# A change to a kernel

A Trainium2 kernel in Tile. Each change is traced through the code before it is run; then its result is given, and at the end why.

## The inputs

From the reference program:

~~~python
D_MODEL = 1024
BATCH = 1
SEQ = 1024
DEPTH = 1
POOL_WINDOWS = (2, 4, 8, 16)
N_POOL_GROUPS = len(POOL_WINDOWS)
POOL_WIDTH = D_MODEL
POOL_GROUP = POOL_WIDTH // N_POOL_GROUPS
HEAD_DIM = 64
N_Q_HEADS = D_MODEL // HEAD_DIM
N_KV_HEADS = 2
GQA_GROUP = N_Q_HEADS // N_KV_HEADS
WINDOW = 128
BLOCK = 128
ROPE_DIM = HEAD_DIM // 4
ROPE_THETA = 500000.0
Q_WIDTH = N_Q_HEADS * HEAD_DIM
KV_WIDTH = N_KV_HEADS * HEAD_DIM
D_FF = 2816
CONV_WIDTH = 3
EPS = 1e-6
IN_WIDTH = POOL_WIDTH + Q_WIDTH + 2 * KV_WIDTH + 2 * D_MODEL
DEPTH_2 = 2
CTX_LEN = 256
GRID_W = 64
Q_BLOCK = 128
ROPE_THETA_2 = 10000.0
NORM_EPS = 1e-6
N_MIXERS = 2
GQA_HEADS = 16
GQA_KV_HEADS = 4
GQA_GROUP_2 = GQA_HEADS // GQA_KV_HEADS
GQA_HEAD_DIM = 64
GQA_WIDTH = GQA_HEADS * GQA_HEAD_DIM
GQA_KV_WIDTH = GQA_KV_HEADS * GQA_HEAD_DIM
GQA_IN_COLS = 2 * GQA_KV_WIDTH + 2 * GQA_WIDTH
GQA_CTX_COLS = 2 * GQA_KV_WIDTH
MLA_HEADS = 16
MLA_NOPE = 64
MLA_ROPE = 32
MLA_V = 64
MLA_Q_LORA = 384
def setup_inputs(seed=0):
    out = dict(first_inputs(seed))
    for name, value in second_inputs(seed + 1).items():
        if name != "x":
            out[name + "_2"] = value
    return out
def setup_inputs(seed=0):
    import zlib
    import numpy as np
    out = dict(_drawn_inputs(seed))
    spreads = {}
    factors = {'b_gate': 2.956,
     'q_norm': 8.0,
     'k_norm': 8.0,
     'sinks': 8.0,
     'conv_b': 4.179,
     'ctx_2': 8.0,
     'c_ctx_2': 4.734,
     'l0_b_mod_2': 8.0,
     'l0_norm_2': 8.0,
     'l0_q_norm_2': 8.0,
     'l0_k_norm_2': 8.0,
     'l1_b_mod_2': 8.0,
     'l1_norm_2': 8.0,
     'l1_kv_a_norm_2': 8.0,
     'l1_q_a_norm_2': 8.0,
     'l1_w_q_b_2': 5.495,
     'l1_q_norm_2': 8.0,
     'l1_k_nope_norm_2': 8.0,
     'l1_k_rope_norm_2': 8.0}
    for name, (base, spread) in spreads.items():
        noise = np.random.default_rng([zlib.crc32(name.encode()), seed]).standard_normal(out[name].shape)
        drawn = base * np.exp(spread * noise) if base else spread * noise
        out[name] = __import__('jax').numpy.asarray(drawn.astype(out[name].dtype))
    for name, factor in factors.items():
        out[name] = (out[name] * factor).astype(out[name].dtype)
    return out
~~~

## The kernel

This version passes the check below. Parts that the changes do not touch are left out, as marked.

~~~python
from contextlib import ExitStack, nullcontext
import concourse.bass as bass
import concourse.tile as tile
from concourse import mybir
from concourse.masks import make_identity
F32 = mybir.dt.float32
F32R = mybir.dt.float32r
BF16 = mybir.dt.bfloat16
I32 = mybir.dt.int32
AF = mybir.ActivationFunctionType
ALU = mybir.AluOpType
AX = mybir.AxisListType
PSUM = bass.MemoryType.PSUM
DRAM = bass.MemoryType.DRAM
P = 128
D = 1024
S = 1024
L = 256
KD = D // P
EPS = 1e-6
NEG = -1.0e30
FF = 2816
# ... lines 23 to 30 stand in the diff
    ("n1", 8), ("b1q", 64), ("b1k", 64), ("sink", 16), ("bgate", 16), ("pscale", 8),
    ("n2", 8), ("cw", 132), ("cb", 44), ("l0n", 8), ("l0b", 24), ("l1n", 8), ("l1b", 24),
]
SMALL2 = [
    ("l0q", 64), ("l0qp", 64), ("l0k", 64), ("l0kp", 64),
]
SMALL3 = [
    ("kva", 256), ("qa", 384), ("l1q", 96), ("l1qp", 32), ("kr", 32), ("krp", 32), ("kn", 64),
]
class Unit:
    def __init__(self):
        self.pts = {}
class Kernel:
    def __init__(self, ctx, tc, I, out, dbg=None):
        self.ctx, self.tc, self.nc, self.I, self.out = ctx, tc, tc.nc, I, out
# ... lines 46 to 52 left out
    def pri(self, key):
        n = CFG[2]["pri"].get(key)
        return self.tc.high_priority(n) if n else nullcontext()
    def t(self, pool, tag, shape, dt, bufs):
        self.n += 1
        return pool.tile(list(shape), dt, tag=tag, name=f"{tag}_{self.n}", bufs=bufs)
    def w2(self, tag, bufs, n=512, dt=F32):
        return self.t(self.B, tag, (P, n), dt, bufs)
    def sm(self, n, dt=F32):
        return self.t(self.SM, f"sm{n}", (P, n), dt, 24 if n <= 8 else 8)
    def ps(self, tag, dt=F32, shape=(P, 512)):
        return self.t(self.G, tag, shape, dt, self.gbufs[tag])
    def dram(self, name, shape, dt=F32):
        return self.DR.tile(list(shape), dt, tag=name, name=name, bufs=1)
    def load(self, dst, src):
        with self.tc.issue_after(self.pin.ins) if self.pin else nullcontext():
            return self.nc.sync.dma_start(dst, src)
    def store(self, dst, src, key):
        queue = self.nc.gpsimd if key in CFG[2]["sq"] else self.nc.sync
# ... lines 72 to 75 left out
    def split(self, hi, lo, src):
        self.nc.scalar.copy(hi, src)
        self.nc.vector.tensor_tensor(lo, src, hi.bitcast(F32), op=ALU.subtract)
    def high(self, e, hi, src):
        if e == "A":
            self.nc.scalar.copy(hi, src)
        else:
            self.engine(e).tensor_scalar(hi, src, 1.0, 1.0, ALU.mult, ALU.mult)
    def engine(self, e):
        return self.nc.gpsimd if e == "P" else self.nc.vector
    def load_w(self, src, n, tag="w"):
        with self.pri("w"):
            return self.load_w_(src, n, tag)
    def load_w_(self, src, n, tag="w"):
# ... lines 90 to 93 left out
        hi = self.t(pool, tag + "h", (P, size), F32R, nh)
        lo = self.t(pool, tag + "l", (P, size), F32R, nh)
# ... lines 96 to 98 left out
        eng = nc.gpsimd if self.wlo and self.nw % self.wlo == 0 else nc.vector
        eng.tensor_tensor(lo[:, :n], raw[:, :n], hi[:, :n].bitcast(F32), op=ALU.subtract)
        return hi, lo
    def load_wk(self, src, K, width, tag="w"):
        per = self.wb[tag][0] // width
        out = []
        for k0 in range(0, K, per):
            kk = min(per, K - k0)
            hi, lo = self.load_w(src[:, k0 * width:(k0 + kk) * width], kk * width, tag)
# ... lines 108 to 116 left out
    def proj_fm(self, w, x, evac, order, K=KD, tag="GF", wtag="w"):
# ... lines 118 to 180 left out
    def norm_apply_(self, rb, xs, n, outs, scale, shift=None, step=512, spare=()):
        nc = self.nc
        tag, bufs = self.nh
        for c in range(0, n, step):
            cs = slice(c, min(n, c + step))
            for k in range(KD):
                hi, lo = (a[:, cs] for a in outs(k))
                h = self.w2(tag, bufs)[:, :cs.stop - c]
                nc.vector.scalar_tensor_tensor(h, xs(k)[:, cs], scale(k), rb[:, cs], ALU.mult, ALU.mult)
                if shift is None:
                    nc.scalar.copy(hi, h)
                    eng = nc.gpsimd if k in spare else nc.vector
# ... lines 193 to 203 left out
        for nm, w in parts:
            self.so[nm] = tile_[:, o:o + w]
            o += w
    def setup(self):
        nc, tc, ctx = self.nc, self.tc, self.ctx
# ... lines 209 to 216 left out
        self.identr = c([P, P], F32R, "identr")
# ... lines 218 to 227 left out
    def transpose_blocks(self, src, dst, tag, evac="act"):
        nc = self.nc
        for g0 in range(0, len(src), 4):
            g = min(4, len(src) - g0)
            pt = self.ps(tag, F32R)
            for i in range(g):
                nc.tensor.transpose(pt[:, i * P:(i + 1) * P], src[g0 + i], self.identr)
            s = pt[:, :g * P].bitcast(F32)
            d = dst[g0 // 4]
            if len(d.shape) == 3:
                s = s.rearrange("p (g j) -> p g j", g=g)
            if evac == "act":
                nc.scalar.copy(d, s)
            else:
                nc.vector.tensor_copy(d, s)
    def rope_tables_b1(self):
        nc, I = self.nc, self.I
# ... lines 245 to 259 left out
        parts = (6.28125, 0.00193500518798828125, 3.019915981956753e-07)
        half_pi, lim = 1.5707963705062866, 3.1415925
        for i, quarter in enumerate((0.0, 0.25)):
# ... lines 263 to 278 left out
    def head_norm(self, ps, nh, d, post, tag="q"):
# ... lines 280 to 289 left out
    def partial_rope_b1(self, qn, gain, t0, nh):
        nc = self.nc
        qg = self.w2("qa", 2)[:, :2 * nh * 64]
# ... lines 293 to 301 left out
        for a0, a1 in ((0, 8), (8, 0)):
# ... lines 303 to 309 left out
    def block1(self):
        nc, tc, I = self.nc, self.tc, self.I
# ... lines 312 to 320 left out
        self.T = op("T1", "right")
# ... lines 322 to 327 left out
        K = [[self.t(self.KV, f"K{kv}{p}", (P, S), F32R, 1) for p in range(2)] for kv in range(2)]
        V = [self.t(self.KV, f"V{kv}", (P, 8, 64), F32, 1) for kv in range(2)]
# ... lines 330 to 338 left out
        def make_h(rb, xs):
            H = [(self.t(self.H, "h", (P, 512), F32R, 16), self.t(self.H, "h", (P, 512), F32R, 16))
# ... lines 341 to 345 left out
        X = [x_first(k) for k in range(KD)]
        H = make_h(self.norm_stats(lambda k: X[k], 512, "GX"), lambda k: X[k])
        self.rope_tables_b1()
        for c in range(2):
# ... lines 350 to 367 left out
            for i, (ch, u) in enumerate(units):
                q1 = stage.pop(i)()
# ... lines 370 to 372 left out
                for j in range(2):
                    t = 2 * u + j
                    back = self.window_front(ch, 4 * c + t, q1[:, 4 * j:4 * j + 4], K[ch // 2], V[ch // 2])
# ... lines 376 to 387 left out
            if c == 0:
                X = {}
# ... lines 390 to 393 left out
                H = make_h(rb, xs)
# ... lines 395 to 399 left out
    def advance(self, gens, n):
        while gens and n:
            try:
                next(gens[0])
                n -= 1
            except StopIteration:
                gens.pop(0)
    def out_b1(self):
# ... lines 408 to 410 left out
        Y = {}
# ... lines 412 to 436 left out
        nc, I = self.nc, self.I
# ... lines 438 to 464 left out
        nc, tc, I = self.nc, self.tc, self.I
# ... lines 466 to 468 left out
        T = op("T2", "right")
# ... lines 470 to 475 left out
        tiles = {}
# ... lines 477 to 532 left out
    def keys_b1(self, c, xtm, K, V):
        nc = self.nc
        w = self.load_wk(self.I["w_kv"], KD, 256, "v")
        for t0 in (4 * c, 4 * c + 2):
# ... lines 537 to 539 left out
            kc = self.w2("qb", 2)[:, :256]
            nc.scalar.copy(kc.rearrange("p (t c) -> p t c", t=2), pv[:, :, 0:128])
            kn = self.head_norm(kc, 4, 64, 1.0)
            kg = self.partial_rope_b1(kn, self.so["b1k"], t0, 2)
# ... lines 544 to 553 left out
    def queries_b1(self, xtm, w, t0):
# ... lines 555 to 557 left out
        qg = self.partial_rope_b1(qn, self.so["b1q"], t0, 4)
        hl = self.t(self.T, "qs", (P, 8, 2, 64), F32R, 2)
        self.split(hl[:, :, 0, :], hl[:, :, 1, :], qg.rearrange("p (h j) -> p h j", h=8))
        def rest():
            q1 = self.t(self.T, "q1", (P, 8, P), F32R, 2)
# ... lines 563 to 567 left out
    def pool_branch(self, c, g, xfm, carry, before):
        nc, I = self.nc, self.I
        win = WINDOWS[g]
        ph, us, sums, tps = [], [], [], []
# ... lines 572 to 583 left out
        def window_sums(j):
            cur = us[j]
            sh = 1
            while sh < win:
                nx = self.t(self.T, "u", (P, 528), F32, 4)
                lo = 2 * sh - 1
# ... lines 590 to 633 left out
    def attn_gate(self, c, g, xfm, bt):
        nc = self.nc
        tas = []
        def evac(m, _, ps):
            ta = self.w2("tp", 4)
            nc.scalar.activation(ta, ps, AF.Tanh, bias=self.bg2[:, 8 + m:9 + m], scale=0.5)
            tas.append(ta)
# ... lines 641 to 650 left out
    def window_front(self, ch, n, q1, K, V):
        with self.pri("wf"):
            return self.window_front_(ch, n, q1, K, V)
    def window_front_(self, ch, n, q1, K, V):
# ... lines 655 to 658 left out
        for hp in range(2):
            ps = self.ps("GS")
            for j in range(2):
                for part in range(2):
                    self.score = nc.tensor.matmul(ps[:, j * 256:(j + 1) * 256], lhsT=q1[:, 2 * hp + j],
                                                  rhs=K[part][:, k0 * P:k0 * P + 256], start=part == 0,
                                                  stop=part == 1)
            nc.vector.tensor_tensor(p[:, 2 * hp:2 * hp + 2, :], ps.rearrange("p (h j) -> p h j", h=2),
                                    mk.unsqueeze(1).to_broadcast([P, 2, 256]), op=ALU.add)
        nm = self.sm(4)
        nc.vector.tensor_reduce(nm, p, axis=AX.X, op=ALU.max, negate=True)
        nm2 = self.sm(4)
        nc.vector.tensor_tensor(nm2, nm, self.nsink[:, 4 * ch:4 * ch + 4], op=ALU.min)
        es = self.sm(4)
        nc.vector.tensor_tensor(es, nm2, self.so["sink"][:, 4 * ch:4 * ch + 4], op=ALU.add)
        es2 = self.sm(4)
        nc.scalar.activation(es2, es, AF.Exp)
        sums = self.sm(4)
        for h in range(4):
            nc.scalar.activation(p[:, h], p[:, h], AF.Exp, bias=nm2[:, h:h + 1], accum_out=sums[:, h:h + 1])
        tot = self.sm(4)
        nc.vector.tensor_tensor(tot, sums, es2, op=ALU.add)
        rs = self.sm(4)
# ... lines 682 to 686 left out
        def back(bt, blk):
            po = self.ps("GO")
            order = (0, 2, 1, 3)
            for kt in kts:
                tp = self.ps("GX")
                for j, h in enumerate(order):
                    nc.tensor.transpose(tp[:, j * P:(j + 1) * P], p[:, h, kt * P:(kt + 1) * P], self.ident)
                pt = self.t(self.T, "pt", (P, 512), F32, 3)
                nc.scalar.copy(pt, tp)
                for a in range(2):
                    nc.tensor.matmul(po[64 * a:64 * a + 64, 0:256], lhsT=V[:, k0 + kt],
# ... lines 698 to 747 stand in the diff
        sums = self.t(self.T, "sums", (P, 2, 16), F32, 2)
        self.nc.gpsimd.memset(sums, 0.0)
        return sums
    def attn_select(self):
        nc = self.nc
        e = self.t(self.T, "rt", (16, 2, P), F32, 1)[:, 0, 0:8]
        nc.vector.tensor_tensor(e, self.ident[0:16, 0:8], self.ident[0:16, 8:16], op=ALU.add)
        self.sel = self.t(self.T, "sel", (16, 4, 2, 64), F32R, 1)
        for a in range(2):
            nc.vector.tensor_copy(self.sel[:, :, a], e.rearrange("c (m a) -> c m a", a=2)[:, :, a:a + 1]
                                  .to_broadcast([16, 4, 64]))
    def attn_finish(self, sums, order, o, y):
        nc = self.nc
        tot = self.sm(16)
        nc.vector.tensor_tensor(tot, sums[:, 0], sums[:, 1], op=ALU.add)
        rs = self.sm(16)
        nc.vector.reciprocal(rs, tot)
        hl = self.t(self.T, "rhl", (P, 2, 2, 4, 2), F32R, 1)
        src = rs.rearrange(order, a=2, i=2)
        nc.vector.tensor_scalar(hl[:, :, 0], src, 0.5, None, ALU.mult)
        nc.vector.scalar_tensor_tensor(hl[:, :, 1], src, 0.5, hl[:, :, 0].bitcast(F32), ALU.mult, ALU.subtract)
        yield
        pt = self.ps("GX", F32R)
        for i in range(2):
            nc.tensor.transpose(pt[0:16, i * P:(i + 1) * P], hl[:, i].rearrange("p b m a -> p (b m a)"), self.identr)
        rt = self.t(self.T, "rt", (16, 2, P), F32R, 1)
        nc.scalar.copy(rt, pt[0:16, 0:256].bitcast(F32).rearrange("p (i j) -> p i j", i=2))
        yield
        for i in range(2):
            pb = self.ps("GX")
# ... lines 778 to 780 left out
            cs = slice(512 * i, 512 * i + 512)
# ... lines 782 to 784 left out
    def probs(self, u, k0, kk, js):
        with self.pri("p"):
            return self.probs_(u, k0, kk, js)
    def probs_(self, u, k0, kk, js):
        nc = self.nc
        tp = self.ps("GX")
        for i in range(kk):
            for a, j in enumerate(js):
                o = (i * len(js) + a) * P
                nc.tensor.transpose(tp[:, o:o + P], u.p[j][:, (k0 + i) * P:(k0 + i + 1) * P], self.ident)
        pt = self.t(self.T, "pt", (P, 512), F32, self.ptbufs)
        if self.how[(k0 // 4) * 2 + js[0]] == "A":
            nc.scalar.copy(pt, tp)
        else:
            nc.vector.tensor_copy(pt, tp)
        for i in range(kk):
            for a, j in enumerate(js):
                o = (i * len(js) + a) * P
                u.pts[(k0 + i, j)] = pt[:, o:o + P]
    def values(self, u):
        with self.pri("v"):
            return self.values_(u)
# ... lines 807 to 828 stand in the diff
                self.probs(bu, 0, 4, (int(o[1]),))
            elif o[0] == "b" and bu:
# ... lines 831 to 847 stand in the diff
        o = self.w2(tag, 2)
        ov = o[:, :2 * nh * d].rearrange("p (t h d) -> p t h d", t=2, h=nh)
        t2 = self.w2("qc", 1)
        tv = t2[:, :2 * nh * d].rearrange("p (t h d) -> p t h d", t=2, h=nh)
        bc = lambda a: a[:, t0:t0 + 2].unsqueeze(2).to_broadcast([P, 2, nh, a.shape[-1]])
        nc.vector.tensor_tensor(ov, qn, bc(c), op=ALU.mult)
        q = d // 4
        for a in range(4):
            b = a ^ 1
            nc.gpsimd.tensor_tensor(tv[:, :, :, a * q:(a + 1) * q], qn[:, :, :, b * q:(b + 1) * q],
# ... lines 858 to 860 left out
    def rope_gain(self, pool, cos, sin, g, gp, d, name):
# ... lines 862 to 864 left out
        bc = lambda a: a.unsqueeze(1).to_broadcast([P, 8, d])
# ... lines 866 to 868 left out
    def h_tiles(self, pool, tag, n, bufs):
        out = []
        for _ in range(KD):
            hl = self.t(pool, tag, (P, 2, n), F32R, bufs)
            out.append((hl[:, 0], hl[:, 1]))
# ... lines 874 to 877 left out
    def l0_proj(self, H0, hc, make_h1, pools):
        nc, I = self.nc, self.I
        right, left = pools
        self.K = [[self.t(right, f"k{g}{p}", (P, S), F32R, 1) for p in range(2)] for g in range(4)]
        self.Kc = [self.t(right, f"kc{g}", (P, 2, L), F32R, 1) for g in range(4)]
        self.V = self.t(right, "v", (P, 10, 4, 64), F32, 1)
        qc, qs = self.l0_tabs["q"]
        kc, ks = self.l0_tabs["k"]
        lag = []
        def keys(x, w, t0, ctx):
# ... lines 888 to 891 left out
            if ctx:
                kg = self.w2("qa", 2).rearrange("p (t h d) -> p t h d", t=2, h=4)
                nc.gpsimd.tensor_tensor(kg.rearrange("p t h d -> p (t h) d"), kv.rearrange("p t h d -> p (t h) d"),
                                        self.so["l0k"].unsqueeze(1).to_broadcast([P, 8, 64]), op=ALU.mult)
            else:
                kg = self.axial_rope(kv, kc, ks, t0, 4, 64, "qa")
            src = kg.rearrange("p t h d -> p (t h) d")
            hls = []
            hi = self.t(self.T, "qs", (P, 8, 2, 64), F32R, self.qsbufs)
            lo = self.t(self.T, "qs", (P, 8, 2, 64), F32R, self.qsbufs)
            srcb = src.unsqueeze(2).to_broadcast([P, 8, 2, 64])
            self.split(hi, lo, srcb)
            def rest():
                for g in range(4):
                    for part, hl in enumerate((hi, lo)):
                        dst = self.Kc[g][:, part] if ctx else self.K[g][part][:, t0 * P:(t0 + 2) * P]
                        self.transpose_blocks([hl[:, t * 4 + g].rearrange("p a j -> p (a j)") for t in range(2)],
                                              [dst], "GX")
            lag.append(rest)
        def values(x, w, t0, ctx):
            ps = self.ps("GQ")
            self.pair_tm(ps, x, w, t0, 256)
            kt = 8 if ctx else t0
            pv = ps.rearrange("p (t h d) -> p t h d", t=2, h=4)
            nc.scalar.copy(self.V[:, kt:kt + 2], pv)
        def queries(g):
            def f(x, w, t0, ctx):
                ps = self.ps("GQ")
                self.pair_tm(ps, x, w, t0, 256)
                qn = self.head_norm(ps, 8, 64, 0.125)
                qv = qn.rearrange("p (t h d) -> p t h d", t=2, h=4)
                if ctx:
                    qg = self.w2("qa", 2).rearrange("p (t h d) -> p t h d", t=2, h=4)
                    nc.gpsimd.tensor_tensor(qg.rearrange("p t h d -> p (t h) d"),
                                            qv.rearrange("p t h d -> p (t h) d"),
                                            self.so["l0q"].unsqueeze(1).to_broadcast([P, 8, 64]), op=ALU.mult)
# ... lines 928 to 934 stand in the diff
                                          [q1[:, 0], q1[:, 1]], "GX")
                    t = 8 if ctx else t0
                    self.store(self.q_d[t:t + 2, g].rearrange("t p j -> p t j"), q1.bitcast(F32), "q")
                lag.append(rest)
            return f
        chunks = [("w_k", keys), ("w_v", values)] + [(("w_q", g), queries(g)) for g in range(4)]
        def src(nm):
            return I["l0_" + nm] if isinstance(nm, str) else I["l0_w_q"][nm[1]]
        def tm(units):
            w = self.load_wk(src(chunks[0][0]), KD, 256, "v")
            for i, (_, f) in enumerate(chunks):
                for j, (x, t0, ctx) in enumerate(units):
                    if j == len(units) - 1 and i + 1 < len(chunks):
                        nxt = self.load_wk(src(chunks[i + 1][0]), KD, 256, "v")
                    f(x, w, t0, ctx)
                    while len(lag) > 2:
                        lag.pop(0)()
                w = nxt
        def view(H):
            return lambda k, t: tuple(a[:, (t % 4) * P:(t % 4 + 1) * P] for a in H[k])
        def gate(c, H, fill=lambda: None):
            def evac(m, _, ps):
                n = ps.shape[-1]
# ... lines 958 to 962 left out
            for m in range(8):
                self.proj_fm(lambda m: I["l0_w_g"][m], lambda k, _: H[k], evac, [(m, (c,))], wtag="v")
                while lag:
                    lag.pop(0)()
                fill()
# ... lines 968 to 971 left out
        Y = self.h_tiles(self.HP, "hc", 256, 8)
        gen = [self.l0_ctx(Y)]
        gate(0, H0, lambda: self.advance(gen, CFG[2]["ctx"]))
        H1 = make_h1()
        self.advance(gen, 99)
        out = [self.l0_out(2, lambda k, _: Y[k], lambda: self.w2("x", 2), "GF", "v")]
        self.advance(out, CFG[2]["out"])
        u1 = [(view(H1), 4, False), (view(H1), 6, False)]
        tm(u1)
        gate(1, H1, lambda: self.advance(out, 1))
    def l0_ctx(self, Y):
# ... lines 983 to 985 left out
        def front(i):
            m, t = units[i]
            g, hp = m // 2, m % 2
            if hp == 0 and t == 0:
                self.cq = self.t(self.T, "q1", (P, 2, 512), F32R, 2)
# ... lines 991 to 996 left out
            nm = self.sm(2)
# ... lines 998 to 1000 left out
            for j in range(2):
                nc.scalar.activation(p[:, j], ps[:, j], AF.Exp, bias=nm[:, j:j + 1], accum_out=ss[:, j:j + 1])
            rs = self.sm(2)
# ... lines 1004 to 1007 left out
        def turn(i):
# ... lines 1009 to 1014 left out
            pt = self.w2("qb", 2)
            nc.scalar.copy(pt, tp)
            st[i] = pt
        def back(i):
            m, t = units[i]
            pt = st.pop(i)
            po = self.ps("GQ")[:, 0:P]
            for k in range(2):
                for j in range(2):
                    o = (2 * k + j) * P
                    nc.tensor.matmul(po[64 * j:64 * j + 64], lhsT=self.V[:, 8 + k, m // 2], rhs=pt[:, o:o + P],
                                     start=k == 0, stop=k == 1)
            if t == 0:
                self.co = self.t(self.T, "co", (P, 256), F32, 2)
            nc.vector.tensor_copy(self.co[:, t * P:(t + 1) * P], po)
            if t == 1:
                gs = self.t(self.T, "cg", (P, 256), F32, 2)
                self.load(gs, self.g_d[m, :, S:S + L])
                nc.gpsimd.tensor_tensor(gs, gs, self.co, op=ALU.mult)
                self.split(*Y[m], gs)
        for i in range(len(units) + 2):
# ... lines 1036 to 1039 left out
            if 0 <= i - 2:
                back(i - 2)
            yield
    def l0_attn(self):
        nc, I = self.nc, self.I
        def units():
            for qt in range(8):
                gs = self.t(self.T, "gs", (P, S), F32, 1)
                ins = self.load(gs.rearrange("p (m j) -> p m j", m=8),
                                self.g_d[:, :, qt * P:(qt + 1) * P].rearrange("m p j -> p m j"))
                if qt == CFG[2]["pin"]:
                    pins.append(ins)
                o = self.t(self.T, "oo", (P, S), F32, 2)
                sums = self.attn_sums()
                if qt in (0, 4):
                    Y = [self.t(self.YP, "y", (P, 2, 512), F32R, 8) for _ in range(8)]
                for g in range(4):
                    q1 = self.t(self.T, "q1", (P, 4, P), F32R, 3)
                    nc.gpsimd.dma_start(q1, self.q_d[qt, g].rearrange("p (h j) -> p h j", h=4))
# ... lines 1059 to 1066 stand in the diff
                        def back(po, m=m, gs=gs, o=o, sums=sums, qt=qt, Y=Y):
                            nc.vector.tensor_tensor(o[:, m * P:(m + 1) * P], po, gs[:, m * P:(m + 1) * P], op=ALU.mult)
                            if m < 7:
                                return
                            def y(i, v):
                                v = v.rearrange("p (m j) -> p m j", m=4)
                                sl = slice((qt % 4) * P, (qt % 4 + 1) * P)
                                for k in range(4):
                                    yh, yl = (Y[4 * i + k][:, a, sl] for a in range(2))
                                    self.high(self.eng[0], yh, v[:, k])
                                    self.engine(self.eng[1]).tensor_tensor(yl, v[:, k], yh.bitcast(F32), op=ALU.subtract)
                                    if k % 2:
                                        yield
                            while fills:
                                self.advance(fills, 1)
                            fills.append(self.attn_finish(sums, "p (i m a) -> p i m a", o, y))
                            if qt == 3:
                                fills.append(self.l0_out(0, lambda k, _: (Y[k][:, 0], Y[k][:, 1]), y_x, pin=pins[0]))
                            elif qt == 7:
                                self.Y = Y
                        u.back = back
# ... lines 1088 to 1091 left out
        self.attn_run(units(), lambda: self.advance(fills, 1))
        self.advance(fills, 99)
    def l0_out(self, c, y, x_tile, tag="GX", wtag="w", pin=None):
        nc, I = self.nc, self.I
        gate = self.mod[0][1 if c == 2 else 0]
        def evac(m, _, ps):
            n = ps.shape[-1]
            x = x_tile()[:, :n]
            cs = slice(c * 512, c * 512 + 512)
            self.load(x, I["ctxT"][m] if c == 2 else self.x2_d[m, :, cs])
# ... lines 1102 to 1105 left out
            else:
                self.store(self.x3_d[m, :, cs], x, "x3")
                self.dump("x3", (m, slice(None), cs), x)
# ... lines 1109 to 1113 left out
    def l1_proj(self, H0, hc, make_h1, right, tabs):
        nc, I = self.nc, self.I
        self.KVN = [self.t(right, f"kvn{u}", (P, 4, 256), F32R, 1) for u in range(5)]
        self.KR = self.t(right, "kr", (P, S + L), F32R, 1)
        qn_tiles = {}
        qc, qs, kc, ks = tabs
        def latents(x, w, t0, ctx):
            u = 4 if ctx else t0 // 2
            ss = self.sm(4)
# ... lines 1123 to 1147 left out
            if ctx:
                kg = krs[:, 64:128].rearrange("p (t h d) -> p t h d", t=2, h=1)
                nc.vector.tensor_tensor(kg[:, :, 0], kv[:, :, 0],
                                        self.so["kr"].unsqueeze(1).to_broadcast([P, 2, 32]), op=ALU.mult)
            else:
                kg = self.axial_rope(kv, kc, ks, t0, 1, 32, "qb")
# ... lines 1154 to 1177 left out
        def queries(ch, w, t0):
            ss = self.sm(8)
            pss = []
            for i in range(2):
# ... lines 1182 to 1186 left out
                nc.vector.tensor_reduce(ss[:, 4 * i:4 * i + 4], sq.rearrange("p (h j) -> p h j", h=4),
                                        axis=AX.X, op=ALU.add)
                pss.append(ps)
            r = self.rsqrt(ss, 8, 1.0 / 96, 96.0 ** -0.5)
            qf = self.t(self.T, "qf", (P, 2, 4, 96), F32, 2)
# ... lines 1192 to 1203 left out
        def gate(c, H):
            def evac(m, _, ps):
# ... lines 1206 to 1210 left out
            for m in range(8):
                self.proj_fm(lambda m: I["l1_w_g"][m], lambda k, _: H[k], evac, [(m, (c,))])
                yield
        def half(c, H, extra):
            x = view(H)
            w = self.load_wk(I["l1_w_kr"], KD, 288, "v")
            for xx, t0, ctx in extra:
                latents(xx, w, t0, ctx)
# ... lines 1219 to 1224 left out
            for ch in range(4):
                self.advance(g, CFG[2]["gates"][c][2 * ch])
                w = self.load_wk(I["l1_w_qb"][ch], 3, 384, "v")
                for t0 in (4 * c, 4 * c + 2):
                    queries(ch, w, t0)
                    if t0 == 4 * c:
                        self.advance(g, CFG[2]["gates"][c][2 * ch + 1])
            self.advance(g, 9)
        half(0, H0, [])
        H1 = make_h1()
        half(1, H1, [(view(hc), 0, True)])
    def l1_heads(self, hp):
        nc, I = self.nc, self.I
        K2 = self.t(self.T, "k2", (P, 2, S + L), F32R, 2)
        V2 = self.t(self.T, "v2", (P, 10, 2, 64), F32, 3)
        w = self.load_wk(I["l1_w_kvb"][hp], 2, 256)
        kg = self.t(self.T, "kg", (P, 5, 4, 64), F32, 1)
        ss = self.sm(20)
        for u in range(5):
            ps = self.ps("GX")
# ... lines 1245 to 1249 left out
            nc.scalar.copy(kg[:, u], pv[:, :, 0:64])
            nc.scalar.copy(V2[:, 2 * u:2 * u + 2].rearrange("p t h d -> p (t h) d"), pv[:, :, 64:128])
            sq = self.t(self.T, "ka", (P, 4, 64), F32, 1)
            nc.scalar.activation(sq, kg[:, u], AF.Square)
            nc.vector.tensor_reduce(ss[:, 4 * u:4 * u + 4], sq, axis=AX.X, op=ALU.add)
            yield
        r = self.rsqrt(ss, 20, 1.0 / 64)
        yield
        yield
        def split_k(us):
            hls = []
# ... lines 1261 to 1279 stand in the diff
                hls += split_k((u,))
# ... lines 1281 to 1313 stand in the diff
        self.heads = {}
# ... lines 1315 to 1321 stand in the diff
                K2, V2, Q = self.heads[hp]
                gs = self.t(self.T, "gs", (P, S), F32, 1)
                self.load(gs, self.g1_d[hp])
                o = self.t(self.T, "oo", (P, S), F32, 2)
# ... lines 1326 to 1334 stand in the diff
                    def back(po, qt=qt, o=o, gs=gs, hp=hp, sums=sums):
                        nc.vector.tensor_tensor(o[:, qt * P:(qt + 1) * P], po, gs[:, qt * P:(qt + 1) * P], op=ALU.mult)
                        if qt < 7:
                            return
                        def y(i, v):
                            self.store(self.y1_d[hp, :, 512 * i:512 * i + 512], v, "y1")
                            yield
                        nxt.insert(0, self.attn_finish(sums, "p (i m a) -> p i m a", o, y))
# ... lines 1343 to 1349 stand in the diff
    def l1_out(self):
        nc, I = self.nc, self.I
        Y = {}
        for k in range(KD):
            for c in range(2):
                yf = self.w2("yf", 3)
                self.load(yf, self.y1_d[k, :, c * 512:c * 512 + 512])
                hl = self.t(self.T, "y", (P, 2, 512), F32R, 16)
                self.split(hl[:, 0], hl[:, 1], yf)
                Y[(k, c)] = (hl[:, 0], hl[:, 1])
        gate = self.mod[1][0]
        def evac(m, c, ps):
            cs = slice(c * 512, c * 512 + 512)
            x = self.w2("xr", 3)
            self.load(x, self.x3_d[m, :, cs])
# ... lines 1365 to 1368 left out
def build(tc, I, out, dbg=None, stage=9):
    with ExitStack() as ctx:
        kk = Kernel(ctx, tc, I, out, dbg)
# ... lines 1372 to 1376 left out
        kk.x2_d = kk.dram("x2_d", [KD, P, S])
        kk.wlo = CFG[2]["wlo"][0]
# ... lines 1379 to 1383 left out
        kk.XP = e_x.enter_context(pool("X", "right"))
        kk.X1 = [kk.t(kk.XP, f"x1_{k}", (P, S), F32, 1) for k in range(KD)]
        hp = e_h.enter_context(pool("H2"))
        kk.H2 = [(kk.t(hp, f"h{k}", (P, S), F32R, 1), kk.t(hp, f"l{k}", (P, S), F32R, 1)) for k in range(KD)]
        kk.wlo = CFG[2]["wlo"][1]
        kk.out_b1()
        kk.wlo = CFG[2]["wlo"][2]
# ... lines 1391 to 1393 left out
        hp = e_hl.enter_context(pool("H3"))
        def ctx_load(k):
            x = kk.w2("yf", 3)[:, :L]
            kk.load(x, I["ctxT"][k])
            return x
        kk.HP = hp
        hc = kk.h_tiles(hp, "hc", 256, 8)
        kk.mod_norm(0, 1, ctx_load, L, hc)
        down(0)
        H0 = kk.h_tiles(hp, "h", 512, 8)
# ... lines 1404 to 1426 left out
        kk.T = e_p.enter_context(pool("T3"))
        tb = kk.t(kk.T, "q1", (P, 2, 8, 64), F32, 2)
        kk.load(tb, I["c_rope0"])
        for nm in "qk":
# ... lines 1431 to 1451 left out
        kk.T = e_p.enter_context(pool("T4"))
# ... lines 1453 to 1458 left out
        kk.qt_d = kk.dram("qt_d", [4, 8, P, 384])
# ... lines 1460 to 1467 left out
        hp = e_p.enter_context(pool("H5", "right"))
# ... lines 1469 to 1474 left out
        def make_h(c):
            H = kk.h_tiles(hp, "h", 512, 8)
# ... lines 1477 to 1493 left out
        kk.T = e_p.enter_context(pool("T5"))
# ... lines 1495 to 1508 left out
        kk.T = e_p.enter_context(pool("T6"))
# ... lines 1510 to 1521 left out
        kk.T = e_p.enter_context(pool("T7"))
# ... lines 1523 to 1528 left out
def layout(inp):
# ... lines 1530 to 1561 left out
    w0 = ar["l0_w_in_2"]
# ... lines 1563 to 1574 left out
    parts = {
# ... lines 1576 to 1610 left out
    I = {k: nc.dram_tensor("in_" + k, v.shape, mybir.dt.from_np(v.dtype), kind="ExternalInput").ap()
         for k, v in arrays.items()}
# ... lines 1613 to 1618 left out
~~~

## The check

Each version is built for the chip and then run in the instruction-level simulator with its race detector on. The run must end, and the outputs must be finite and agree with the reference within bounds. A version can fail by a data race, a semaphore race, a deadlock, NaN or inf, wrong values, a read of memory that it has not written, or a refusal by the build. The simulator fills memory that was never written with NaN and refuses most reads of bytes that still belong to an earlier tile. Tile gives a tile its slot at its first write; tiles of one tag take their slots in the order in which the code first writes them, while other ready work may be reordered; a deadlock over slots is found when the kernel is built.

## Change 1, to the kernel above

~~~diff
--- before.py
+++ after.py
@@ -23,8 +23,8 @@
 NFF = FF // P
 FF_CHUNKS = (4, 4, 4, 4, 3, 3)
 WINDOWS = (2, 4, 8, 16)
-CFG = [dict(order="er w0 a0 sr f a1 f e0 e1 b0 f b1 m0 m1 c f", how="ADAAD", p=5, pt=11, eng="PP"),
-       dict(order="er w0 f e0 e1 a0 f a1 b0 sr f m0 b1 f c f m1", how="ADAAD", p=3, pt=11, eng="PPPP"),
+CFG = [dict(order="e0 e1 er f f a0 a1 f b0 b1 c f s", how="ADAAD", p=5, pt=8, eng="PP"),
+       dict(order="e0 e1 er f f a0 a1 f b0 b1 c f s", how="ADAAD", p=4, pt=8, eng="PPPP"),
        dict(step=512, spare=(1, 4, 7), stats=5, ctx=2, out=3, wlo=(3, 2, 4, 3, 3, 3, 0, 4), pri={}, pin=3, hold=(), fill=((2,) * 8, (2,) * 8), gates=((1, 1, 1, 1, 0, 1, 3, 1), (1,) * 8), eng0="DAPD", wv3=(1024, 2, 4), wv2=(512, 4, 6), w0=(512, 3, 4), wv1=(512, 2, 4), w4=(512, 3, 4), w2=(512, 2, 4), sq=("qt", "y1", "q"))]
 RSQRT_MAGIC = float(0x5F1FFFF9)
 SMALL1 = [
@@ -698,50 +698,76 @@
                                      rhs=pt[:, 256 * a:256 * a + 256], start=kt == 0, stop=kt == kts[-1])
             nc.vector.tensor_copy(bt[:, :, blk * P:(blk + 1) * P], po[:, 0:256].rearrange("p (m j) -> p m j", m=2))
         return back
-    def scores_rest(self, u):
+    def spine(self, group):
+        tc, bb = self.tc, self.nc.cur_bb.bb.instructions
+        edge = lambda a, b: tc.add_manual_dep(
+            a, b.name, mybir.DependencyInfo(mybir.DependencyClass.NoSync, mybir.DependencyReason.DATA), reason="spine")
+        ids = {id(i.ins) for i in group}
+        first, pe = group[0].ins, group[0].ins.engine
+        before = []
+        for i in reversed(bb):
+            if i is self.spine_last:
+                break
+            if i.engine == pe and id(i) not in ids:
+                before.append(i)
+        for i in before:
+            if self.spine_last is not None:
+                edge(i, self.spine_last)
+            edge(first, i)
+        if not before and self.spine_last is not None:
+            edge(first, self.spine_last)
+        for a, b in zip(group, group[1:]):
+            edge(b.ins, a.ins)
+        self.spine_last = group[-1].ins
+    def scores(self, u):
         with self.pri("s"):
-            return self.scores_rest_(u)
-    def scores_rest_(self, u):
-        nc = self.nc
-        np_ = len(u.qs[0])
+            return self.scores_(u)
+    def scores_(self, u):
+        nc = self.nc
         u.sr = self.ps("SR", shape=(P, 2, 256))
+        u.s2 = [self.ps("S2", shape=(P, 1024)) for _ in range(2)]
+        u.p = [None, None]
+        for j, (q, k) in enumerate(u.rope):
+            for c in range(2):
+                nc.tensor.matmul(u.s2[j][:, c * 512:(c + 1) * 512], lhsT=q, rhs=k[:, c * 512:(c + 1) * 512],
+                                 start=True, stop=False)
+            nc.tensor.matmul(u.sr[:, j], lhsT=q, rhs=k[:, S:S + L], start=True, stop=False)
+        group = []
+        parts = ((0, 0), (0, 1), (1, 0))
+        for pieces in zip((0, 1, 4, 2, 3), (0, 1, 2, 3, 4)):
+            for i, (a, b) in enumerate(parts):
+                for j, c in enumerate(pieces):
+                    rows = slice(64 * j, 64 * j + 64)
+                    o = u.sr[:, j] if c == 4 else u.s2[j][:, c * 256:(c + 1) * 256]
+                    group.append(nc.tensor.matmul(o, lhsT=u.q[a][rows], rhs=u.k(b, c)[rows],
+                                                  start=i == 0 and not u.rope, stop=i == 2))
+        return group
+    def maxima(self, u):
+        with self.pri("s"):
+            return self.maxima_(u)
+    def maxima_(self, u):
+        nc = self.nc
+        nmb = self.sm(2)
+        u.nm = []
         for j in range(2):
-            for i in range(np_):
-                nc.tensor.matmul(u.sr[:, j], lhsT=u.qs[j][i], rhs=u.k_rest[j][i], start=i == 0, stop=i == np_ - 1)
-        nmb = self.sm(2)
-        nc.vector.tensor_reduce(nmb, u.sr, axis=AX.X, op=ALU.max, negate=True)
-        u.nm = [nmb[:, j:j + 1] for j in range(2)]
-        u.s2 = [None, None]
-        u.p = [None, None]
-    def scores_main(self, u, j):
-        with self.pri("s"):
-            return self.scores_main_(u, j)
-    def scores_main_(self, u, j):
-        nc = self.nc
-        np_ = len(u.qs[0])
-        s2 = self.ps("S2", shape=(P, 1024))
-        for c in range(u.n_main // 512):
-            for i in range(np_):
-                nc.tensor.matmul(s2[:, c * 512:(c + 1) * 512], lhsT=u.qs[j][i],
-                                 rhs=u.k_main[j][i][:, c * 512:(c + 1) * 512],
-                                 start=i == 0, stop=i == np_ - 1)
-        nma = self.sm(1)
-        nc.vector.tensor_reduce(nma, s2[:, :u.n_main], axis=AX.X, op=ALU.max, negate=True)
-        nm = self.sm(1)
-        nc.vector.tensor_tensor(nm, nma, u.nm[j], op=ALU.min)
-        u.s2[j] = s2
-        u.nm[j] = nm
+            nma = self.sm(1)
+            nc.vector.tensor_reduce(nma, u.s2[j], axis=AX.X, op=ALU.max, negate=True)
+            if j == 0:
+                nc.vector.tensor_reduce(nmb, u.sr, axis=AX.X, op=ALU.max, negate=True)
+            nm = self.sm(1)
+            nc.vector.tensor_tensor(nm, nma, nmb[:, j:j + 1], op=ALU.min)
+            u.nm.append(nm)
     def exp_rest(self, u, j):
         with self.pri("e"):
             return self.exp_rest_(u, j)
     def exp_rest_(self, u, j):
-        u.p[j] = self.t(self.T, "p", (P, 1280), F32, self.pbufs)
         self.nc.scalar.activation(u.p[j][:, u.n_main:u.n_main + 256], u.sr[:, j], AF.Exp, bias=u.nm[j],
                                   accum_out=u.sums[:, 1, u.col + j:u.col + j + 1])
     def exp_main(self, u, j):
         with self.pri("e"):
             return self.exp_main_(u, j)
     def exp_main_(self, u, j):
+        u.p[j] = self.t(self.T, "p", (P, 1280), F32, self.pbufs)
         self.nc.scalar.activation(u.p[j][:, :u.n_main], u.s2[j][:, :u.n_main], AF.Exp, bias=u.nm[j],
                                   accum_out=u.sums[:, 0, u.col + j:u.col + j + 1])
     def attn_sums(self):
@@ -807,22 +833,19 @@
     def values_(self, u):
         nkt = (u.n_main + 256) // P
         po = self.ps("GX")[:, 0:P]
+        group = []
         for kt in range(nkt):
             for j in range(2):
-                self.nc.tensor.matmul(po[64 * j:64 * j + 64], lhsT=u.v(kt, j), rhs=u.pts.pop((kt, j)),
-                                      start=kt == 0, stop=kt == nkt - 1)
-        u.back(po)
-    def attn_step(self, nu, u, bu, vu, fill):
+                group.append(self.nc.tensor.matmul(po[64 * j:64 * j + 64], lhsT=u.v(kt, j), rhs=u.pts.pop((kt, j)),
+                                                   start=kt == 0, stop=kt == nkt - 1))
+        return group, lambda: u.back(po)
+    def attn_step(self, nu, u, bu, fill):
         for o in self.order.split():
             if o == "f":
                 fill()
             elif o == "er" and u:
                 self.exp_rest(u, 0)
                 self.exp_rest(u, 1)
-            elif o == "sr" and nu:
-                self.scores_rest(nu)
-            elif o[0] == "m" and nu:
-                self.scores_main(nu, int(o[1]))
             elif o[0] == "e" and u:
                 self.exp_main(u, int(o[1]))
             elif o[0] == "a" and bu:
@@ -831,17 +854,28 @@
                 self.probs(bu, 4, 4, (int(o[1]),))
             elif o == "c" and bu:
                 self.probs(bu, 8, 2, (0, 1))
-            elif o[0] == "w" and vu:
-                self.values(vu)
+            elif o == "s":
+                group = self.scores(nu) if nu else []
+                back = None
+                if bu:
+                    more, back = self.values(bu)
+                    group += more
+                if group:
+                    self.spine(group)
+                if nu:
+                    self.maxima(nu)
+                if back:
+                    back()
     def attn_cfg(self, c):
         self.order, self.how, self.pbufs, self.ptbufs, self.eng = (c[k] for k in ("order", "how", "p", "pt", "eng"))
     def attn_run(self, units, fill=lambda: None):
-        q = [None] * 4
+        self.spine_last = None
+        q = [None] * 3
         for u in units:
-            q = [u] + q[:3]
+            q = [u] + q[:2]
             self.attn_step(*q, fill)
-        for _ in range(3):
-            q = [None] + q[:3]
+        for _ in range(2):
+            q = [None] + q[:2]
             self.attn_step(*q, fill)
     def axial_rope(self, qn, c, s, t0, nh, d, tag):
         nc = self.nc
@@ -928,7 +962,12 @@
                 else:
                     qg = self.axial_rope(qv, qc, qs, t0, 4, 64, "qa")
                 hl = self.t(self.T, "qs", (P, 8, 2, 64), F32R, self.qsbufs)
-                self.split(hl[:, :, 0, :], hl[:, :, 1, :], qg.rearrange("p t h d -> p (t h) d"))
+                if ctx:
+                    parts = [hl[:, :, i] for i in range(2)]
+                else:
+                    parts = [hl.rearrange("p (m i) a d -> p m i a d", i=2)[:, :, i] for i in range(2)]
+                self.split(*parts, qg.rearrange("p t h d -> p (t h) d") if ctx
+                           else qg.rearrange("p t (m a) d -> p (t m) a d", a=2))
                 def rest():
                     q1 = self.t(self.T, "q1", (P, 2, 512), F32R, 2)
                     self.transpose_blocks([hl[:, i].rearrange("p a j -> p (a j)") for i in range(8)],
@@ -1059,8 +1098,9 @@
                     for hp in range(2):
                         m = 2 * g + hp
                         u = Unit()
-                        u.qs = [[q1[:, 2 * hp + j]] * 2 for j in range(2)]
-                        u.k_main, u.k_rest = [self.K[g]] * 2, [[self.Kc[g][:, i] for i in range(2)]] * 2
+                        u.q, u.rope = [q1[:, 2 * hp + i] for i in range(2)], []
+                        u.k = lambda i, c, g=g: (self.Kc[g][:, i] if c == 4
+                                                 else self.K[g][i][:, c * 256:c * 256 + 256])
                         u.n_main = S
                         u.v = lambda kt, j, g=g: self.V[:, kt, g]
                         u.sums, u.col = sums, 2 * m
@@ -1261,19 +1301,19 @@
             for u in us:
                 rb = r[:, 4 * u:4 * u + 4].unsqueeze(2).to_broadcast([P, 4, 64])
                 self.engine(self.eng[0]).tensor_tensor(kg[:, u], kg[:, u], rb, op=ALU.mult)
-                hl = self.t(self.T, "kc", (P, 4, 2, 64), F32R, 4)
-                self.high(self.eng[1], hl[:, :, 0], kg[:, u])
-                self.engine(self.eng[2]).tensor_tensor(hl[:, :, 1], kg[:, u], hl[:, :, 0].bitcast(F32), op=ALU.subtract)
+                hl = self.t(self.T, "kc", (P, 2, 4, 64), F32R, 4)
+                self.high(self.eng[1], hl[:, 0], kg[:, u])
+                self.engine(self.eng[2]).tensor_tensor(hl[:, 1], kg[:, u], hl[:, 0].bitcast(F32), op=ALU.subtract)
                 hls.append((u, hl))
             return hls
         def stack_k(hls):
             for u, hl in hls:
                 pt = self.ps("GX", F32R)
-                for h in range(2):
+                for i in range(2):
                     for t in range(2):
-                        nc.tensor.transpose(pt[:, (2 * h + t) * P:(2 * h + t + 1) * P],
-                                            hl[:, 2 * t + h].rearrange("p a d -> p (a d)"), self.identr)
-                nc.scalar.copy(K2[:, :, u * 256:(u + 1) * 256], pt.bitcast(F32).rearrange("p (h j) -> p h j", h=2))
+                        nc.tensor.transpose(pt[:, (2 * i + t) * P:(2 * i + t + 1) * P],
+                                            hl[:, i, 2 * t:2 * t + 2].rearrange("p h d -> p (h d)"), self.identr)
+                nc.scalar.copy(K2[:, :, u * 256:(u + 1) * 256], pt.bitcast(F32).rearrange("p (i j) -> p i j", i=2))
         hls = []
         for u in range(8):
             if u < 5:
@@ -1281,33 +1321,31 @@
             if u >= 3:
                 stack_k(hls[u - 3:u - 2])
             yield
-        self.heads[hp] = (K2, V2, [])
-    def l1_queries(self, hp, h):
-        nc = self.nc
-        qf = self.t(self.T, "qh", (P, 8, 96), F32, 1)
-        o = (hp % 2) * 192 + h * 96
-        self.load(qf, self.qt_d[hp // 2, :, :, o:o + 96].rearrange("t p j -> p t j"))
-        qq = [self.t(self.T, "q", (P, 8, P), F32R, 12) for _ in range(3)]
+        self.heads[hp] = (K2, V2)
+    def l1_queries(self, hp):
+        nc = self.nc
+        qf = self.t(self.T, "qh", (P, 8, 2, 96), F32, 1)
+        o = (hp % 2) * 192
+        self.load(qf, self.qt_d[hp // 2, :, :, o:o + 192].rearrange("t p (h j) -> p t h j", h=2))
+        qq = [self.t(self.T, "q", (P, 8, P), F32R, 8) for _ in range(4)]
         parts = []
-        for half in range(2):
-            ts = slice(4 * half, 4 * half + 4)
-            qnp = qf[:, ts, 0:64].unsqueeze(2).to_broadcast([P, 4, 2, 64])
-            qr = qf[:, ts, 64:96].unsqueeze(2).to_broadcast([P, 4, 2, 32])
-            s1 = self.t(self.T, "s1", (P, 4, 2, 64), F32R, 2)
-            s2 = self.t(self.T, "s2", (P, 4, 2, 64), F32R, 2)
-            s3 = self.t(self.T, "s3", (P, 4, 2, 2, 32), F32R, 2)
-            for hi, lo, x in ((s1, s2, qnp), (s3[:, :, :, 0], s3[:, :, :, 1], qr)):
+        for quarter in range(4):
+            ts = slice(2 * quarter, 2 * quarter + 2)
+            s1 = self.t(self.T, "s1", (P, 2, 2, 2, 64), F32R, 4)
+            s3 = self.t(self.T, "s3", (P, 2, 2, 2, 2, 32), F32R, 4)
+            qr = qf[:, ts, :, 64:96].unsqueeze(3).to_broadcast([P, 2, 2, 2, 32])
+            for hi, lo, x in ((s1[:, 0], s1[:, 1], qf[:, ts, :, 0:64]), (s3[:, :, :, 0], s3[:, :, :, 1], qr)):
                 self.high(self.eng[1], hi, x)
                 self.engine(self.eng[3]).tensor_tensor(lo, x, hi.bitcast(F32), op=ALU.subtract)
-            parts.append((s1, s2, s3))
+            parts.append(([s1[:, i].rearrange("p t h d -> p t (h d)") for i in range(2)]
+                          + [s3[:, :, h].rearrange("p t a b d -> p t (a b d)") for h in range(2)]))
             yield
         for half in range(2):
             ts = slice(4 * half, 4 * half + 4)
-            for i, s in enumerate(parts[half]):
-                v = s.rearrange("p t a d -> p t (a d)") if i < 2 else s.rearrange("p t a b d -> p t (a b d)")
-                self.transpose_blocks([v[:, t] for t in range(4)], [qq[i][:, ts]], "GX")
-                if half == 1 and i == 2:
-                    self.heads[hp][2].append(qq)
+            for i in range(4):
+                self.transpose_blocks([parts[2 * half + t // 2][i][:, t % 2] for t in range(4)], [qq[i][:, ts]], "GX")
+                if half == 1 and i == 3:
+                    self.heads[hp] += (qq,)
                 yield
     def l1_attn(self):
         nc = self.nc
@@ -1315,7 +1353,7 @@
         nxt = []
         self.attn_select()
         eng, self.eng = self.eng, CFG[2]["eng0"]
-        self.advance([self.l1_heads(0), self.l1_queries(0, 0), self.l1_queries(0, 1)], 99)
+        self.advance([self.l1_heads(0), self.l1_queries(0)], 99)
         self.eng = eng
         def units():
             for hp in range(8):
@@ -1326,9 +1364,8 @@
                 sums = self.attn_sums()
                 for qt in range(8):
                     u = Unit()
-                    u.qs = [[q[:, qt] for q in Q[h]] for h in range(2)]
-                    u.k_main = [[K2[:, h, 0:S], K2[:, h, 0:S], self.KR[:, 0:S]] for h in range(2)]
-                    u.k_rest = [[K2[:, h, S:S + L], K2[:, h, S:S + L], self.KR[:, S:S + L]] for h in range(2)]
+                    u.q, u.rope = [Q[i][:, qt] for i in range(2)], [(Q[2 + h][:, qt], self.KR) for h in range(2)]
+                    u.k = lambda i, c, K2=K2: K2[:, i, c * 256:c * 256 + 256]
                     u.n_main = S
                     u.v = lambda kt, h, V2=V2: V2[:, kt, h]
                     u.sums, u.col = sums, 2 * qt
@@ -1343,7 +1380,7 @@
                     u.back = back
                     yield u
                     if qt == 0 and hp < 7:
-                        nxt.extend([self.l1_heads(hp + 1), self.l1_queries(hp + 1, 0), self.l1_queries(hp + 1, 1)])
+                        nxt.extend([self.l1_heads(hp + 1), self.l1_queries(hp + 1)])
                 self.advance(nxt, 99)
         self.attn_run(units(), lambda: self.advance(nxt, 1))
         self.advance(nxt, 99)
~~~

### Trace

1. The diff, in order.
   - CFG: new step orders; `p` 5/4, `pt` 8.
   - `spine`: NoSync edges on TensorE.
   - `scores`: SR tile (P,2,256), two S2 tiles (P,1024), full-row rope matmuls, then 64-row matmuls with `start=i == 0 and not u.rope`.
   - `maxima`: reductions moved after the matmuls. `exp_main` now makes `u.p[j]`.
   - `values_`: returns its matmuls and a closure. `attn_step`/`attn_run`: three-deep pipeline.
   - Block 0 queries: `hl` re-laid so that a block holds two heads. Units get `u.q`, `u.k`.
   - Block 1: `hl` "kc" becomes (P,2,4,64), and K2's second axis is hi/lo. `l1_queries` serves both heads; `q` 12→8 slots, `s1`/`s3` 4 slots each, `qh` doubled.

2. Pipeline order. With "e0 e1 er f f a0 a1 f b0 b1 c f s", a unit is nu, then u, then bu. `e0` creates `u.p[0]` before `er` writes its columns 1024:1280, and `s` set `u.p = [None, None]` one step earlier. In bu's step the probs write `pts` for kt 0–3 (a0,a1), 4–7 (b0,b1) and 8–9 (c): ten kt by two j, all before `values` pops them in `s`. Five pt tiles per step fit 8 slots. u and bu hold two p tiles each, four in all, which `p=4` covers. The two drain trips bring the last unit to bu. Closed.

3. Does a slot or spine edge form a cycle? The S2 and SR tiles of nu are written after `e0 e1 er` of u has read the old ones, both in program order. `spine` points every edge from a later instruction to an earlier one, among them the group's first to each instruction in `before`, and each of those to `spine_last`. No printed line reverses that. How the instruction list compares by identity is the builder's matter. `q` at four tiles a pair of heads with two pairs live needs 8 slots; the q writes for hp+2 start after the first unit of hp+1, when hp's scores are already issued. Closed on the printed lines.

4. Space. Per partition, `q` drops 4×4096 bytes and block 1's pt drops 3×2048. `p` gains 5120, `qh` gains 3072, and `s1`/`s2`/`s3` go from six to eight 2048-byte slots, a gain of 4096. The net is a reduction; no sum is needed.

5. Block 0 layout. `hl.rearrange("p (m i) a d -> p m i a d", i=2)[:, :, i]` has shape (P,4,2,64), and so does the source "p (t m) a d". Block index is 4t+2m+i, and its 128 columns hold head 0 then head 1. After the transpose, `q1[:, 2*hp+i]` has head j on rows 64j..64j+63, with i selecting hi or lo. K was written from `src.unsqueeze(2).to_broadcast([P, 8, 2, 64])`, so both halves of its rows hold the key. `u.q[a][rows]` with `u.k(b, c)[rows]` matches on partitions 0 and 64. The products are hi·hi, hi·lo and lo·hi. The ctx arm keeps the old form. Closed.

6. Block 1 layout. `hl[:, i, 2*t:2*t+2]` gives rows (h d), stored to K2[:, i, u*256+t*128]. `s1[:, i]` as "p t (h d)" gives matching rows; `s3[:, :, h]` as (a b d) keeps hi/lo, repeat, 32, giving 128 rows against KR. `qr` is (P,2,2,2,32), and its t and h steps, 192 and 96, combine into one step of 96. `s1` and `s3` each have four live tiles and four slots. `Q[0..1]` are nope hi/lo and `Q[2+h]` is rope. Closed.

7. Row tiles. Do two row tiles meet in one bank? The pairs are (0,0), (1,1), (4,2), (2,3), (3,4). Banks: s2[0] low with s2[1] low; the same again; SR with s2[1] high; s2[0] high with s2[1] high; s2[0] high with SR. Neighbours across pairs also differ, for example s2[1] high then s2[0] high. SR from row tile 0 (third pair) and from row tile 64 (fifth pair) are a whole pair apart, and the Trainium skill's TensorE page states that matmuls start and complete in program order. Closed.

8. Written bits with no rope (block 0). In s2[0] low bank, c=0 starts, adds twice and finishes; then c=1 starts and clears the bank's bits, when c=0 needs no more adds. The high bank and SR go the same way, sr[:,0] finishing in the third pair before sr[:,1] starts in the fifth. Closed.

9. Written bits with rope (block 1), on S2. `nc.tensor.matmul(u.s2[j][:, c * 512:(c + 1) * 512], ..., start=True, stop=False)` fills one whole bank per c, with one start per bank. The later matmuls all have start False and add to both 256-column halves. Closed.

10. Written bits with rope, on SR. SR is 2×256 fp32 = 2048 bytes, exactly one bank.
    - j=0: `nc.tensor.matmul(u.sr[:, j], lhsT=q, rhs=k[:, S:S + L], start=True, stop=False)` writes columns 0:256 and sets their bits.
    - j=1: the same line with start=True writes columns 256:512 on the same 128 partitions. The Trainium skill's PSUM page states that a first matmul clears bits over the whole 2 KiB bank on the quadrants written. The bits of columns 0:256 become clear; their data stays.
    - Third pair, j=0, c=4, i=0: start is `i == 0 and not u.rope` = False, onto sr[:,0] with clear bits. It overwrites the rope product rather than adding. i=1 and i=2 then add to the nope product only.
    - Fifth pair, j=1: bits set, so it adds correctly.

    Can scheduling avoid this? The rope matmuls are emitted before the group, and `spine` collects them in `before` and adds `edge(first, i)`, so both starts precede every group matmul. The loss occurs on every unit of block 1.

11. Effect. For the first head of each pair, the 256 context columns lose the 32-dimension rope term, while the other 1024 keep it. The softmax of those heads therefore mixes unlike scores. The inputs scale `l1_q_norm_2` and `l1_k_rope_norm_2` by 8, so the missing term is not small. All values remain finite: `maxima` takes the maximum over the same corrupted numbers, and everything read has been written.

12. Weighing. Layouts, slots, order and bank neighbours close. The SR double start is certain on every schedule, raises no error on the chip by the PSUM page, and reaches `y1_d` and the output through eight of sixteen heads. The forecast is finite wrong values; the remaining doubt is how wide the bounds are.

Verdict before the run: it gives wrong values (chance of passing: 18 in 100).

### Result

The version failed with a data race.

~~~text
PsumBankConflict: PSUM bank conflict (core 0): PE WRITE(SR_4183_18539) and the earlier PE WRITE(SR_4183_18539) both use PSUM bank 0, partitions 0-31, and nothing orders them: the earlier instruction is PE instruction #9226 and engine PE is only synchronized with PE instructions through #9161. PSUM collision: two Tensor Engine matmuls from different row tiles (stationary operands at SBUF partitions 0 and 64, tiling mode 64x128) write the same PSUM bank quadrant (partitions 0-127 and 0-127) without ordering. The PE array runs different row tiles of one tiling mode concurrently; on trn2 this is NRT error 1004 (PSUM_COLLISION) at 4 or more fp32 columns per matmul and silently wrong sums at 1-2 columns.
Prior Instruction I-18558 :  PE Matmult out=[dt.float32@SR_4183_18539_set:[[512, 128], [1, 256]]] in=[dt.float32r@kc0_3026_13471_set:[[512, 64], [1, 256]], dt.float32r@q1_4182_18537_set+128:[[512, 64], [1, 128]]] start_tensor_calc=False stop_tensor_calc=True tile_size=(64, 128) tile_position=(0, 0) 
Current Instruction I-18567 :  PE Matmult out=[dt.float32@SR_4183_18539_set+256:[[512, 128], [1, 256]]] in=[dt.float32r@kc0_3026_13471_set+32768:[[512, 64], [1, 256]], dt.float32r@q1_4182_18537_set+32768:[[512, 64], [1, 128]]] start_tensor_calc=True stop_tensor_calc=False tile_size=(64, 128) tile_position=(64, 0) 
~~~

## Trying a fix

I-18558 is the last row-0 matmul into `u.sr[:, 0]` (third pair, `stop=i == 2`); I-18567 is the first row-64 matmul into `u.sr[:, 1]` (fifth pair). Both halves fill one bank. PE is synchronized only through #9161, short of #9226; queue order does not order row tiles. The `zip` loop of 64-row matmuls set this off. A real wait is one repair; a Vector read between the halves supplies one without needing another bank, whose availability rests on left-out `gbufs`. Step 10's second start also moves behind the finished first half. In block 1, `s3` changed from hi, lo, hi, lo to hi, hi, lo, lo while KR did not, so rope products likely mismatch; the old order is restored.

~~~diff
--- before.py
+++ after.py
@@ -727,4 +727,5 @@
         u.sr = self.ps("SR", shape=(P, 2, 256))
         u.s2 = [self.ps("S2", shape=(P, 1024)) for _ in range(2)]
+        u.nmb = self.sm(2)
         u.p = [None, None]
         for j, (q, k) in enumerate(u.rope):
@@ -732,8 +733,14 @@
                 nc.tensor.matmul(u.s2[j][:, c * 512:(c + 1) * 512], lhsT=q, rhs=k[:, c * 512:(c + 1) * 512],
                                  start=True, stop=False)
-            nc.tensor.matmul(u.sr[:, j], lhsT=q, rhs=k[:, S:S + L], start=True, stop=False)
+            if j == 0:
+                nc.tensor.matmul(u.sr[:, j], lhsT=q, rhs=k[:, S:S + L], start=True, stop=False)
         group = []
         parts = ((0, 0), (0, 1), (1, 0))
         for pieces in zip((0, 1, 4, 2, 3), (0, 1, 2, 3, 4)):
+            if pieces[1] == 4:
+                nc.vector.tensor_reduce(u.nmb[:, 0:1], u.sr[:, 0], axis=AX.X, op=ALU.max, negate=True)
+                if u.rope:
+                    q, k = u.rope[1]
+                    group.append(nc.tensor.matmul(u.sr[:, 1], lhsT=q, rhs=k[:, S:S + L], start=True, stop=False))
             for i, (a, b) in enumerate(parts):
                 for j, c in enumerate(pieces):
@@ -748,5 +755,5 @@
     def maxima_(self, u):
         nc = self.nc
-        nmb = self.sm(2)
+        nmb = u.nmb
         u.nm = []
         for j in range(2):
@@ -754,5 +761,5 @@
             nc.vector.tensor_reduce(nma, u.s2[j], axis=AX.X, op=ALU.max, negate=True)
             if j == 0:
-                nc.vector.tensor_reduce(nmb, u.sr, axis=AX.X, op=ALU.max, negate=True)
+                nc.vector.tensor_reduce(nmb[:, 1:2], u.sr[:, 1], axis=AX.X, op=ALU.max, negate=True)
             nm = self.sm(1)
             nc.vector.tensor_tensor(nm, nma, nmb[:, j:j + 1], op=ALU.min)
@@ -1335,5 +1342,6 @@
             s3 = self.t(self.T, "s3", (P, 2, 2, 2, 2, 32), F32R, 4)
             qr = qf[:, ts, :, 64:96].unsqueeze(3).to_broadcast([P, 2, 2, 2, 32])
-            for hi, lo, x in ((s1[:, 0], s1[:, 1], qf[:, ts, :, 0:64]), (s3[:, :, :, 0], s3[:, :, :, 1], qr)):
+            for hi, lo, x in ((s1[:, 0], s1[:, 1], qf[:, ts, :, 0:64]),
+                              (s3[:, :, :, :, 0], s3[:, :, :, :, 1], qr)):
                 self.high(self.eng[1], hi, x)
                 self.engine(self.eng[3]).tensor_tensor(lo, x, hi.bitcast(F32), op=ALU.subtract)
~~~

The reduction waits for every row-0 write to SR, and the same-bank dependency makes the first write of the other half wait for the reduction. The second rope start then clears bits only after the first half needs no more adds. No tile or slot is added. The remaining risks are whether the detector follows the wait through Vector, whether the restored `s3` order matches the left-out KR lines, and a later fault in block 1 that the early stop hid. Chance of passing: 77 in 100.

The patched version stopped with an error in the simulator.

~~~text
RuntimeError: I-29957: start=False matmul into S2_6715_29943 outside an open accumulation group in that PSUM bank (none started, already stopped, or the data belongs to another group): missing start=True?
~~~

### A second try, on top of the first

The run shows the SR conflict gone: block 0 passed its score groups and the simulator reached block 1, where a hidden fault of the change shows. With `u.rope`, one `start=True` matmul opens each 512-column bank of S2. The 64-row matmuls then fill it in two 256-column pieces, c=0 with c=1 and c=2 with c=3, and `stop=i == 2` closes the bank after c=0. Counting from S2_6715_29943, I-29957 is a first addition of c=1: `start` is False and the group is already stopped. This repair keeps the group open until its second piece, so with rope only c=1, c=3 and c=4 stop. A new start would discard the rope product. SR holds one piece per group and already closes correctly.

~~~diff
--- before.py
+++ after.py
@@ -748,5 +748,6 @@
                     o = u.sr[:, j] if c == 4 else u.s2[j][:, c * 256:(c + 1) * 256]
                     group.append(nc.tensor.matmul(o, lhsT=u.q[a][rows], rhs=u.k(b, c)[rows],
-                                                  start=i == 0 and not u.rope, stop=i == 2))
+                                                  start=i == 0 and not u.rope,
+                                                  stop=i == 2 and (not u.rope or c in (1, 3, 4))))
         return group
     def maxima(self, u):
~~~

In both piece orders c=0 precedes c=1 and c=2 precedes c=3, so each S2 bank now has one start and one final stop, and all readers come after. Block 0 keeps a start and a stop per piece. No tile, slot or instruction is added. What remains is whether the checker also wants the earlier columns closed by a matmul naming them, and whether the left-out KR rows fit the restored `s3` order. Chance of passing: 80 in 100.

The patched version passed the check.

The pass confirms the patch as a whole: the `SR` writes are ordered by a real wait, and rope groups stay open through their last piece. No run tested the moved rope start or the `s3` hunk alone, and the latter guesses at left-out `KR` lines. The first try cures the bank conflict: the second `SR` half now waits for a Vector read of the first. The second try changes only stop flags, so it satisfies the simulator's rule on groups and changes no value on a chip. The patched version was not run on a chip.

## Why change 1 failed

The deciding rule, from the message and the Trainium skill's PSUM page, is that different row tiles of one tiling mode writing one bank quadrant need synchronization from software. `spine` adds only NoSync edges, so it supplies none. Before the change `scores_rest_` and `scores_main_` used full-row operands, so no two row tiles met in a bank.

The second fault has its own rule, stated by the simulator: a matmul with `start=False` must fall inside an accumulation group still open in its bank. The old loops opened and closed each 512-column chunk over the same columns. The change opened by bank and closed by 256-column piece.

Harm on a chip from the bank conflict is unclear (not run). The message names error 1004 for concurrent row tiles, but the TensorE page has matmuls start and complete in program order, with eight group matmuls between these two. The PSUM page gives the stop flag no observable effect on hardware, so that refusal is the simulator's.

The trace in hindsight. Step 7 reached the place and closed it wrongly: "SR from row tile 0 (third pair) and from row tile 64 (fifth pair) are a whole pair apart". It took issue distance plus program order as synchronization.

Step 9 closed the S2 groups by looking at starts alone: "The later matmuls all have start False". It did not look at `stop=i == 2`, which closes the bank after its first piece. The second run stopped there.

Step 6 says that `s3` "keeps hi/lo, repeat, 32". The old `s3` of (P,4,2,2,32), written at `s3[:, :, :, 0]`, held repeat, then hi/lo. The new one has one more axis, so the same index gives hi/lo, then repeat, while the diff leaves `KR` alone. Wrong rope scores in block 1 were likely, but no run shows them, and the lines that fill `KR` are not printed.

Step 10's double start on `SR` follows from the PSUM page's bank-wide clear, but was never run alone; the patched version moves the second start behind the finished first half. Steps 11 and 12 ranked that fault first, though block 0 runs earlier and meets the bank conflict.

To carry over. When full-row matmuls are split into row tiles, list for each PSUM bank and 32-partition quadrant which row tiles write it. Give different row tiles of one tiling mode separate banks or quadrants, or put a real wait or an explicit drain between their writes. Neither distance in the issue order nor a NoSync edge satisfies the check. List the starts and stops per bank too: for the simulator, a group opened over a whole bank may stop only at its last piece.
